# A change to a kernel

A Trainium2 kernel in raw Bass. Each change is traced through the code before it is run; then its result is given, and at the end why.

## The inputs

From the reference program:

~~~python
D_MODEL = 1024
BATCH = 1
SEQ = 2048
DEPTH = 1
MLA_HEADS = 8
MLA_Q_RANK = 256
MLA_KV_RANK = 128
MLA_NOPE_DIM = 64
MLA_ROPE_DIM = 32
MLA_QK_DIM = MLA_NOPE_DIM + MLA_ROPE_DIM
MLA_V_DIM = 64
MLA_WIDTH = MLA_HEADS * MLA_V_DIM
DSA_HEADS = 8
DSA_KV_HEADS = 2
DSA_HEAD_DIM = 64
DSA_WIDTH = DSA_HEADS * DSA_HEAD_DIM
DSA_ROT_DIM = DSA_HEAD_DIM // 4
IDX_HEADS = 8
IDX_DIM = 32
IDX_ROT_DIM = IDX_DIM // 4
INDEX_TOPK_MAX = 256
ROPE_THETA = 500000.0
Q_BLOCK = 128
NORM_EPS = 1e-6
IN_SPLITS = (
    MLA_Q_RANK, MLA_KV_RANK, MLA_ROPE_DIM, MLA_WIDTH,
    DSA_HEADS * DSA_HEAD_DIM, DSA_KV_HEADS * DSA_HEAD_DIM,
    DSA_KV_HEADS * DSA_HEAD_DIM, DSA_WIDTH,
    IDX_HEADS * IDX_DIM, IDX_DIM, IDX_HEADS,
    D_MODEL, D_MODEL,
)
D_IN = sum(IN_SPLITS)
N_MIXERS = 4
EPS = 1e-6
NEG = -1e30
BIG = 1e30
T5_BUCKETS = 32
T5_MAX_DIST = 128
ATTN_HEADS = 16
HEAD_DIM = D_MODEL // ATTN_HEADS
KV_HEADS = 4
GQA = ATTN_HEADS // KV_HEADS
SWA_WINDOW = 128
RWKV_HEAD = 64
def setup_inputs(seed=0):
    out = dict(first_inputs(seed))
    for name, value in second_inputs(seed + 1).items():
        if name != "x":
            out[name + "_2"] = value
    return out
def setup_inputs(seed=0):
    import zlib
    import numpy as np
    out = dict(_drawn_inputs(seed))
    spreads = {}
    factors = {'norm_gain': 8.0,
     'b_merge': 8.0,
     'mla_q_norm': 8.0,
     'mla_kv_norm': 8.0,
     'mla_q_gain': 8.0,
     'mla_k_gain': 8.0,
     'dsa_q_gain': 8.0,
     'dsa_k_gain': 8.0,
     'norm_g_2': 5.798,
     'a_sinks_2': 64.0}
    for name, (base, spread) in spreads.items():
        noise = np.random.default_rng([zlib.crc32(name.encode()), seed]).standard_normal(out[name].shape)
        drawn = base * np.exp(spread * noise) if base else spread * noise
        out[name] = __import__('jax').numpy.asarray(drawn.astype(out[name].dtype))
    for name, factor in factors.items():
        out[name] = (out[name] * factor).astype(out[name].dtype)
    return out
~~~

## The kernel

This version passes the check below. Parts that the changes do not touch are left out, as marked.

~~~python
import math
from contextlib import ExitStack
import numpy as np
import concourse.bass as bass
from concourse import mybir
from concourse.alu_op_type import AluOpType as ALU
F32 = mybir.dt.float32
F32R = mybir.dt.float32r
BF16 = mybir.dt.bfloat16
I32 = mybir.dt.int32
ACT = mybir.ActivationFunctionType
AX = mybir.AxisListType
P = 128
T = 2048
NT = T // P
D = 1024
KD = D // P
GT = 512
# ... lines 19 to 22 left out
HD = 64
KV = 2
# ... lines 25 to 32 left out
WH, WKV, WG = 16, 4, 4
# ... lines 34 to 37 left out
    def __init__(self, nc):
        self.nc, self.live = nc, []
# ... lines 40 to 44 left out
    def end_stage(self):
        self.nc.clear_and_free_semaphores(self.live)
        self.nc.all_engine_barrier()
        self.live = []
class Space:
    def __init__(self, nc, *ranges):
        self.nc, self.ranges = nc, [list(r) for r in ranges]
    def __call__(self, name, shape, dtype=F32):
        size = -(-math.prod(shape[1:]) * (2 if dtype == BF16 else 4) // 32) * 32
        for r in self.ranges:
            if r[1] - r[0] >= size:
                r[0] += size
                return self.nc.alloc_sbuf_tensor_at(name, shape, dtype, offset=r[0] - size)
        raise ValueError(f"no room for {name}")
# ... lines 59 to 91 left out
def stage_front(nc, sem, ident, a, h_dram, qkT, qbT, kbT, qiT, kiT, va, vb, wi, bias, mla):
# ... lines 93 to 99 left out
    with ExitStack() as c:
        sb = lambda n, s, d=F32: c.enter_context(nc.sbuf_tensor(f"b_{n}", s, d))
# ... lines 102 to 112 left out
        ch = sb("ch", [P, 3, P], F32R)
# ... lines 114 to 119 left out
        junk = sb("junk", [P, D], BF16)
# ... lines 121 to 129 left out
        ss, ms, sd, rs = (sb(n, [P, NT]) for n in ("ss", "ms", "sd", "rs"))
# ... lines 131 to 139 left out
        raw = [qk[:].rearrange("p a n -> p (a n)")[:, x * D:(x + 1) * D] for x in range(3)] + [
            sq[:, x * D:(x + 1) * D] for x in range(2)]
        slots = len(raw)
# ... lines 143 to 148 left out
        w_in = sem("b_w_in", n_raw)
        x_in, h_stored = sem("b_x_in", 2), sem("b_h_stored", 2)
# ... lines 151 to 162 left out
        rows = lambda t: slice(t * P, (t + 1) * P)
# ... lines 164 to 169 left out
        def is_turned(eng, use):
            eng.wait_ge(turned, ring[use] + 1)
# ... lines 172 to 400 left out
        def _(dve):
# ... lines 402 to 411 left out
            def turn(use):
# ... lines 413 to 415 left out
                if kind == "X":
                    dve.wait_ge(x_hi, 2 * t + j + 1)
                    for x in range(4):
                        k = 4 * j + x
                        last = nc.vector.scalar_tensor_tensor(
# ... lines 421 to 427 left out
                else:
                    z = place(t, j)
                    dve.wait_ge(t_hi, z + 1)
                    for r0, x0, x1 in turned_parts(j):
                        last = nc.vector.tensor_tensor(tl[0:r0, z % S, x0:x1], src[0:r0, x0:x1],
# ... lines 433 to 532 left out
        def _(pool):
# ... lines 534 to 592 left out
            def gains(t):
# ... lines 594 to 596 left out
                for n in range(2):
                    x = heads(t)[:, H * n:H * n + H]
                    last = g.tensor_tensor(x, x, qk_gain[:, n].unsqueeze(1).broadcast_to([P, H, QK]), ALU.mult)
# ... lines 600 to 709 left out
class Attention:
# ... lines 711 to 731 left out
    def sync_unit(self, sp, n): ...
# ... lines 733 to 735 left out
def schedule(units, behind, lead, output_late, batched):
    steps, late = [], []
    blocks = 0
    for n in range(len(units) + behind):
        m = n - behind
        s_steps = []
        if n < len(units):
            for s in range(4):
                keys = units[n]["keys"][s]
# ... lines 745 to 774 left out
def stage_attention(nc, sem, tag, ident, layer, space):
    units = layer.units
    R, S = layer.depth, layer.split_ring
    steps = schedule(units, R - 1, layer.lead, layer.output_late,
                     layer.batched)
    n_b = [sum(len(u["blocks"]) for u in units[:n]) for n in range(len(units) + 1)]
    A = layer.score_banks
# ... lines 782 to 784 left out
    with ExitStack() as c:
        sb = lambda n, s, d=F32: space(f"{tag}_{n}", s, d)
        probs = [layer.place_probs(space, r) for r in range(R)]
# ... lines 788 to 796 left out
        lower = sb("lower", [HD, GT])
        ot = sb("ot", [HD, 2, GT])
        p_s = c.enter_context(nc.psum_tensor(f"{tag}_p_s", [P, A, GT], F32))
        p_t = c.enter_context(nc.psum_tensor(f"{tag}_p_t", [P, B, GT], F32))
        p_o = c.enter_context(nc.psum_tensor(f"{tag}_p_o", [P, 2, GT], F32))
        scored, moved, shifted, exped, turned, hi_done, lo_done, multiplied, inverted, inv_turned, spread_done, weighed, out_done = (
            sem(f"{tag}_{n}") for n in ("scored", "moved", "shifted", "exped", "turned", "hi_done",
                                        "lo_done", "multiplied", "inverted", "inv_turned", "spread_done",
                                        "weighed", "out_done"))
        stored, lowered = sem(f"{tag}_stored", 2), sem(f"{tag}_lowered")
# ... lines 807 to 813 stand in the diff
            ahead = layer.ahead
            for n in range(ahead):
                layer.load(sp, n)
            for n in range(len(units)):
                if n + ahead < len(units):
                    layer.load(sp, n + ahead)
                if n >= 1:
                    sp.wait_ge(out_done, n)
                    sp.dma_start(layer.store(n - 1), ot[:, (n - 1) % 2]).then_inc(stored[(n - 1) % 2], 16)
                layer.sync_unit(sp, n)
            n = len(units) - 1
            sp.wait_ge(out_done, n + 1)
            sp.dma_start(layer.store(n), ot[:, n % 2]).then_inc(stored[n % 2], 16)
            for p in range(2):
                sp.wait_ge(stored[p], 16 * len(range(p, len(units), 2)))
            layer.sync_end(sp)
        @block.tensor
        def _(pe):
# ... lines 832 to 864 left out
            for step in steps:
                if step[0] == "S":
                    _, n, s, ch, k0, w, last = step
# ... lines 868 to 897 left out
        def _(dve):
            layer.dve_start(dve)
            i = 0
            for step in steps:
                if step[0] == "S":
                    _, n, s, ch, k0, w, last = step
# ... lines 904 to 1004 left out
class Mla(Attention):
    scale = QK ** -0.5
    tag = "mla"
    def __init__(self, nc, qkT, va, oT, bias_job, at, lo_odd):
        self.nc, self.qkT, self.va, self.oT, self.bias_job, self.at = nc, qkT, va, oT, bias_job, at
        self.of = [(h, NG - 1 - g if h % 2 else g) for h in range(H) for g in range(NG)]
        self.units = [dict(keys=[P * (NG * g + s + 1) for s in range(4)],
                           blocks=[(j, max(0, j - 4 * g)) for j in range(4 * g + 4)])
                      for _, g in self.of]
        pairs = {("hi", 0): at, ("hi", 1): at + 7 * H_HALF // 4, ("lo", 0): at + H_HALF, ("lo", 1): lo_odd}
        self.q, self.k = ([[nc.alloc_sbuf_tensor_at(f"mla_{x}_{half}{p}", [QK, T], F32R,
                                                    offset=pairs[half, p] + H_HALF // 8 * z) for p in range(2)]
                           for half in ("hi", "lo")] for z, x in enumerate("qk"))
        self.v = nc.alloc_sbuf_tensor_at("mla_v", [P, 2, NT, P], F32R, offset=at + H_HALF // 4)
        self.first_in = [nc.alloc_semaphore(name=f"mla_first_in{g}") for g in range(NG)]
    def place_probs(self, space, r):
        return self.nc.alloc_sbuf_tensor_at(f"mla_probs{r}", [P, 4, T], F32,
                                            offset=self.at + (5 * r + 2) * H_HALF // 4 - r * H_HALF // 2)
    def setup(self, nc, sem, space, sems):
        sb = lambda n, s, d=F32: space(f"mla_{n}", s, d)
        self.sems = sems
# ... lines 1026 to 1040 left out
    def sync_unit(self, sp, n):
        if n % NG == 2 and n // NG < self.bias_job.pieces:
            self.bias_job.store(sp, n // NG)
        if n == NG * (H - 3):
            self.index_in.load_first(sp)
        if n == NG * (H - 1):
            sp.wait_ge(self.sems["multiplied"], self.sems["n_b"][n])
            self.index_in.load_h(sp, 0)
# ... lines 1049 to 1053 left out
    def load_unit(self, sp, n):
        h, g = n // NG, n % NG
        p = h % 2
        if h == 0:
            at, blocks = slice(g * GT, (g + 1) * GT), slice(4 * g, 4 * g + 4)
            done = self.first_in[g]
# ... lines 1060 to 1065 left out
        for half in range(2):
# ... lines 1067 to 1094 left out
WIDE = 2 * GT
# ... lines 1096 to 1100 left out
H_HALF = NT * KD * P * 4
# ... lines 1102 to 1108 left out
    keys = lambda t: P * (t + 1)
# ... lines 1110 to 1114 left out
    steps, given = [("W", 0), ("W", 1)], 0
# ... lines 1116 to 1131 left out
        before, after = tiles[n - 1] if n else None, tiles[n - 2] if n >= 2 else None
# ... lines 1133 to 1143 left out
        done = 0
# ... lines 1145 to 1158 left out
class IndexInputs:
    def __init__(self, nc, space, at, qiT, kiT, wi, h_dram, w_in, b_merge):
        self.nc, self.qiT, self.kiT, self.wi, self.h_dram, self.w_in, self.b_merge = (
            nc, qiT, kiT, wi, h_dram, w_in, b_merge)
        self.hT = [nc.alloc_sbuf_tensor_at(f"i_hT_{n}", [P, NT, KD, P], F32R, offset=at + H_HALF * x)
                   for x, n in enumerate(("hi", "lo"))]
        sb = lambda n, s, d=F32: space(f"i_{n}", s, d)
        self.q = sb("q", [P, 2, H, P], F32R)
        self.k = sb("k", [P, T], F32R)
        self.w = sb("w", [P, NT, H])
        self.bias_m = sb("bias_m", [P, 16])
        self.ws = sb("ws", [P, KD, P])
        self.k_in, self.bias_in, self.w_loaded = (nc.alloc_semaphore(name=f"i_{n}")
                                                  for n in ("k_in", "bias_in", "w_loaded"))
        self.q_in, self.h_in = ([nc.alloc_semaphore(name=f"i_{n}{x}") for x in range(count)]
                                for n, count in (("q_in", 2), ("h_in", NG)))
    def load_h(self, sp, g):
        s = slice(4 * g, 4 * g + 4)
        for half in range(2):
            sp.dma_start(self.hT[half][:, s].rearrange("p t k n -> p t (k n)").bitcast(F32), self.h_dram[half, :, s])\
                .then_inc(self.h_in[g], 16)
    def load_w(self, sp, n):
        c0 = gate_chunks()[n][0]
        sp.dma_start(self.ws[:], self.w_in[:, c0:c0 + P].rearrange("(k p) n -> p k n", p=P))\
            .then_inc(self.w_loaded, 16)
# ... lines 1184 to 1189 left out
    def load_first(self, sp):
        self.load_w(sp, 0)
        self.load_q(sp, 0, self.q_in[0])
        sp.dma_start(self.w[:], self.wi.rearrange("(t p) h -> p t h", p=P)).then_inc(self.k_in, 16)
        for r in range(4):
            sp.dma_start(self.k[IDX * r:IDX * (r + 1)].bitcast(F32), self.kiT[r % 2]).then_inc(self.k_in, 16)
        self.load_q(sp, 1, self.q_in[1])
        sp.dma_start(self.bias_m[:], self.b_merge.rearrange("(j p) -> p j", p=P),
                     allow_slow_non_contiguous=True).then_inc(self.bias_in, 16)
def stage_index(nc, sem, ident, given, space, mask, gates, after):
    with ExitStack() as c:
        sb = lambda n, s, d=F32: space(f"i_{n}", s, d)
# ... lines 1202 to 1228 left out
        p_s = c.enter_context(nc.psum_tensor("i_p_s", [P, 2, WIDE], F32))
        p_l = c.enter_context(nc.psum_tensor("i_p_l", [P, GT], F32))
        p_g = c.enter_context(nc.psum_tensor("i_p_g", [P, 3, GT], F32))
        stored, w_hi, w_split, filled, evacuated = (
            sem(f"i_{n}") for n in ("stored", "w_hi", "w_split", "filled", "evacuated"))
# ... lines 1234 to 1241 left out
        tiles = index_tiles()
# ... lines 1243 to 1309 left out
        def _(act):
            act.wait_ge(bias_in, 16)
            n = 0
            for step in steps:
# ... lines 1314 to 1321 left out
                elif step[0] == "H":
                    _, t, i = step
                    x, keys = place[t], P * (t + 1)
# ... lines 1325 to 1349 left out
        def _(pool):
            nc.gpsimd.iota(steps8[:], pattern=[[1, 8]], base=0, channel_multiplier=0,
                           allow_small_or_imprecise_dtypes=True).then_inc(consts, 1)
            def fix(t):
                keys = P * (t + 1)
# ... lines 1355 to 1367 left out
            def mask_future(t):
                keys = P * (t + 1)
# ... lines 1370 to 1399 left out
        def _(dve):
# ... lines 1401 to 1405 left out
            for step in steps:
# ... lines 1407 to 1415 left out
                x, keys = place[t], P * (t + 1)
# ... lines 1417 to 1489 left out
class Dsa(Attention):
    scale = HD ** -0.5
    tag = "dsa"
    def __init__(self, nc, qbT, kbT, vb, mask, oT, early, late):
        self.nc, self.qbT, self.kbT, self.vb, self.mask, self.oT = nc, qbT, kbT, vb, mask, oT
        self.k_hi = early("dsa_k_hi", [P, KV, T], F32R)
        self.q = early("dsa_q", [P, 2, H, P], F32R)
        self.m = early("dsa_mask", [P, 2, T], BF16)
        self.k_lo = late("dsa_k_lo", [P, KV, T], F32R)
        self.v = late("dsa_v", [P, NT, KV, P], F32R)
        self.q_in, self.m_in, self.kv_in = ([nc.alloc_semaphore(name=f"dsa_{n}{x}") for x in range(count)]
                                            for n, count in (("q_in", 2), ("m_in", 2), ("kv_in", 2)))
        self.units = [dict(keys=[P * (t + 1)] * 4, blocks=[(j, 0) for j in range(t + 1)])
                      for t in range(NT) for g in range(KV)]
    def setup(self, nc, sem, space, sems):
        self.sems = sems
# ... lines 1506 to 1512 left out
        for x, at in enumerate(self.pieces):
# ... lines 1514 to 1516 left out
    def load_keys(self, sp, x, dst, half):
        at = self.pieces[x]
        src = self.kbT[half].rearrange("(g d) t -> d g t", d=HD)[:, :, at]
        for rows in (slice(0, HD), slice(HD, P)):
            sp.dma_start(dst[rows, :, at].bitcast(F32), src).then_inc(self.kv_in[x], 16)
    def load(self, sp, n):
# ... lines 1523 to 1525 left out
        sp.wait_ge(self.sems["moved"], self.sems["n_s"][KV * (t - 1)])
        self.load_queries(sp, t)
    def load_queries(self, sp, t):
        at, keys = slice(t * P, (t + 1) * P), P * (t + 1)
        for half in range(2):
# ... lines 1531 to 1533 left out
        sp.dma_start(self.m[:, t % 2, 0:keys], self.mask[at, 0:keys]).then_inc(self.m_in[t % 2], 16)
    def wait_scores(self, pe, n):
        t = n // KV
        pe.wait_ge(self.q_in[t % 2], 32 * (t // 2 + 1))
# ... lines 1538 to 1543 stand in the diff
        t, g = n // KV, n % KV
        q = self.q[:, t % 2, 4 * g + s]
        self.nc.tensor.matmul(out, q, self.k_hi[:, g, k0:k0 + w], start=True, stop=False)
        return self.nc.tensor.matmul(out, q, self.k_lo[:, g, k0:k0 + w], start=False, stop=True)
    def bias(self, n, s, k0, w):
        return self.m[:, n // KV % 2, k0:k0 + w]
    def values(self, n, j):
        return self.v[:, j, n % KV]
    def store(self, n):
        t, g = n // KV, n % KV
        rows = self.oT[g * 4 * HD:(g + 1) * 4 * HD, t * P:(t + 1) * P]
# ... lines 1555 to 1565 left out
class BiasJob:
    pieces = 4
    def __init__(self, nc, ctx, one_hot, table, spread):
        self.nc, self.one_hot, self.table, self.spread = nc, one_hot, table, spread
        self.row = ctx.enter_context(nc.sbuf_tensor("t_row", [WH, 3 * P], F32))
    def start(self, sem, ctx, ps):
        sb = lambda n, s: ctx.enter_context(self.nc.sbuf_tensor(f"t_{n}", s, F32))
# ... lines 1573 to 1591 left out
        self.stored = sem("t_stored")
# ... lines 1593 to 1600 left out
CHUNKS = 3
# ... lines 1602 to 1619 left out
class FinalInputs:
    def __init__(self, nc, at, band, w_z, hT, oT):
        self.w_z, self.hT, self.oT, self.gain = w_z, hT, oT, band.gain
        self.zh, self.zl = (nc.alloc_sbuf_tensor_at(f"f_z{half}", [P, KD, D], F32R, offset=at + 2 * BAND_W * x)
                            for x, half in enumerate("hl"))
        self.hs = nc.alloc_sbuf_tensor_at("f_hs", [P, 2, 2, KD, 2 * P], F32R, offset=at + 4 * BAND_W)
        self.x = nc.alloc_sbuf_tensor_at("f_x", [P, 2, D], F32, offset=at + 6 * BAND_W)
        self.a = nc.alloc_sbuf_tensor_at("f_a", [P, KD, 2 * P], F32, offset=at + 6 * BAND_W + 8192)
        self.z_in = [nc.alloc_semaphore(name=f"f_z_in{k}") for k in range(KD)]
        self.h_in = [nc.alloc_semaphore(name=f"f_h_in{x}") for x in range(2)]
        self.a_in = nc.alloc_semaphore(name="f_a_in")
# ... lines 1631 to 1633 left out
        for half in range(2):
# ... lines 1635 to 1639 left out
def stage_banded(nc, sem, ident, x1, rs, band, spread, hT, oT, at, final):
# ... lines 1641 to 1646 left out
    ring = {use: r for r, use in enumerate(uses)}
    with ExitStack() as c:
        space = Space(nc, (at + 6 * BAND_W + 8192, nc.sbuf_usable_end))
        sb = lambda n, s, d=F32: space(f"win_{n}", s, d)
        wh, wl, xt, gain, sink, x_in, const_in = (band.wh, band.wl, band.xt, band.gain, band.sink, band.x_in,
                                                  band.const_in)
# ... lines 1653 to 1669 stand in the diff
        inv = sb("inv", [P, 3, 4])
        p_p = c.enter_context(nc.psum_tensor("win_p_p", [P, 2, GT], F32))
        p_t = c.enter_context(nc.psum_tensor("win_p_t", [P, 3, GT], F32))
        p_s = c.enter_context(nc.psum_tensor("win_p_s", [P, 2, 2, 2 * P], F32))
        p_o = c.enter_context(nc.psum_tensor("win_p_o", [P, GT], F32))
        w_in_done = sem("win_w_in", KD // 2)
        x_stored, stored = (sem(f"win_{n}", 2) for n in ("x_stored", "stored"))
        z_hi, z_lo = sem("win_z_hi"), sem("win_z_lo")
        released = sem("win_released", 3)
        (bias_in, w_hi, w_split, x_hi, projected, k_dup, v_hi, q_hi, evacuated, turned, k_hi,
         scored, moved, shifted, sink_shifted, exped, p_hi, multiplied, summed, inverted, x_normed, normed, lowered,
         out_done) = (
            sem(f"win_{n}") for n in
            ("bias_in", "w_hi", "w_split", "x_hi", "projected", "k_dup", "v_hi", "q_hi",
             "evacuated", "turned", "k_hi", "scored", "moved", "shifted", "sink_shifted", "exped", "p_hi",
# ... lines 1685 to 1694 stand in the diff
        def is_turned(eng, use):
            eng.wait_ge(turned, ring[use] + 1)
        @block.sync
        def _(sp):
            def load_x(t):
                if t >= 2:
                    is_turned(sp, ("X", t - 2, 1))
                band.load_x(sp, t)
            for n in range(KD // 2):
                sp.dma_start(raw[n], band.w_qkv[late * KD // 2 + n]).then_inc(w_in_done[n], 16)
            z_after = {52: (0, 1), 58: (2,), 59: (3, 4), 60: (5,), 61: (6, 7)}
            for m in range(2 * WKV + UNITS):
# ... lines 1707 to 1710 left out
                if u >= 0:
                    t, g = divmod(u, WKV)
                    sp.wait_ge(out_done, u + 1)
                    sp.dma_start(oT[g * 4 * HD:(g + 1) * 4 * HD, t * P:(t + 1) * P].rearrange("(h d) t -> d h t", d=HD),
                                 ot[0:HD, u % 2].rearrange("p (h t) -> p h t", t=P)).then_inc(stored[u % 2], 16)
# ... lines 1716 to 1782 left out
        def _(pe):
# ... lines 1784 to 1800 left out
            def project(t, ch, part):
# ... lines 1802 to 1808 left out
                for k in (2 * part, 2 * part + 1):
                    if t == 0 and ch == late:
                        pe.wait_ge(w_split, k + 1)
                    last = mm3(nc.tensor, p_p[:, use % 2], (xh[:, t % 2, k], xl[:, t % 2, k]),
                               (wh[ch][:, k], wl[ch][:, k]), start=k == 0, stop=k == KD - 1)
                if part == 3:
                    last.then_inc(projected, 1)
            def score(u):
# ... lines 1817 to 1836 stand in the diff
                pe.wait_ge(normed, u + 1)
                if r >= 3:
                    pe.wait_ge(released[r % 3], r // 3)
                for x in range(4):
                    last = nc.tensor.transpose(p_t[:, r % 3, x * P:(x + 1) * P],
                                               probs[:, u % 3, x, j * P:(j + 1) * P], ident[:])
                last.then_inc(turned, 1)
            def values(u):
                t, g = divmod(u, WKV)
                blocks = [(1, t % 4)] if t == 0 else [(0, (t - 1) % 4), (1, t % 4)]
                pe.wait_ge(evacuated, CHUNKS * t + 1)
                if u >= 1:
                    pe.wait_ge(out_done, u)
# ... lines 1850 to 1872 left out
        def _(act):
            def evacuate(t, ch):
                use = CHUNKS * t + ch
                act.wait_ge(projected, use + 1)
# ... lines 1877 to 1883 stand in the diff
                    last.then_inc(k_dup, 1)
                    if t >= 4:
                        act.wait_ge(multiplied, WKV * (t - 2))
# ... lines 1887 to 1894 stand in the diff
                kind, t, j = use
                r = ring[use]
                src = p_t[:, r % 3].rearrange("p (a t) -> p a t", t=P)
                if kind == "Q" and j % 2:
                    return
                is_turned(act, use)
                if kind == "X":
                    if t >= 2:
                        act.wait_ge(projected, CHUNKS * (t - 1))
                        act.wait_ge(x_stored[t % 2], 32 * (t // 2))
                    nc.scalar.activation(xh[:, t % 2, 4 * j:4 * j + 4], src, ACT.Copy).then_inc(x_hi, 1)
# ... lines 1906 to 1912 stand in the diff
                    nc.scalar.activation(qT[:, 4 * j:4 * j + 4], src, ACT.Copy).then_inc(released[r % 3], 1)
            def round_probs(u, j):
                r, z = ring["B", u, j], block_index(u, j)
                is_turned(act, ("B", u, j))
                if u >= 2:
                    act.wait_ge(multiplied, u - 1)
                nc.scalar.activation(th[:, z % 3], p_t[:, r % 3].rearrange("p (a t) -> p a t", t=P),
                                     ACT.Copy).then_inc(p_hi, 1)
            def exponentials(u, half):
# ... lines 1922 to 1927 left out
                for x in (2 * half, 2 * half + 1):
                    y = probs[:, u % 3, x, first_key(u):]
                    nc.scalar.activation(y, y, ACT.Exp, bias=shift[:, u % 3, x:x + 1], scale=BAND_SCALE,
# ... lines 1931 to 1939 stand in the diff
            def round_z(k):
                if k == 0:
                    act.wait_ge(projected, CHUNKS * NT)
                act.wait_ge(final.z_in[k], 16)
                nc.scalar.activation(final.zh[:, k], final.x[:, k % 2], ACT.Copy,
                                     scale=gain[:, k:k + 1]).then_inc(z_hi, 1)
            for k in range(KD):
                act.wait_ge(w_in_done[k // 2], 16)
                nc.scalar.activation(wh[late][:, k], raw_of(k), ACT.Copy, scale=gain[:, k:k + 1]).then_inc(w_hi, 1)
# ... lines 1949 to 1964 left out
        def _(dve):
            def evacuate(t, ch):
# ... lines 1967 to 1971 left out
                else:
                    dve.wait_ge(q_hi, 2 * t + ch)
                    src, hi, lo = p, qs[:, ch - 1, :, 0:HD], qs[:, ch - 1, :, HD:P]
                nc.vector.tensor_tensor(lo, src.rearrange("p (h d) -> p h d", d=HD), hi.bitcast(F32),
                                        ALU.subtract).then_inc(evacuated, 1)
            def turn(use):
# ... lines 1978 to 1980 left out
                done = released[r % 3]
                if kind == "X":
                    s = slice(4 * j, 4 * j + 4)
                    dve.wait_ge(x_hi, 2 * t + j + 1)
                    nc.vector.tensor_tensor(xl[:, t % 2, s], src, xh[:, t % 2, s].bitcast(F32),
# ... lines 1986 to 1993 stand in the diff
                        dve.wait_ge(scored, 2 * (WKV * (t - 1) + j) + 2)
                    nc.vector.tensor_copy(qT[:, 4 * j:4 * j + 4], src).then_inc(done, 1)
            def split_probs(u, j):
                r, z = ring["B", u, j], block_index(u, j)
                dve.wait_ge(p_hi, z + 1)
                nc.vector.tensor_tensor(tl[:, z % 3], p_t[:, r % 3].rearrange("p (a t) -> p a t", t=P),
                                        th[:, z % 3].bitcast(F32), ALU.subtract).then_inc(released[r % 3], 1)
            def largest(u):
                g, k0 = u % WKV, first_key(u)
# ... lines 2003 to 2021 left out
                    dve.wait_ge(normed, u - 2)
                nc.vector.reciprocal(inv[:, u % 3], total[:, u % 3]).then_inc(inverted, 1)
            def join(u):
# ... lines 2025 to 2031 stand in the diff
            nc.vector.tensor_scalar(sink8[:], sink[:], 1 / BAND_SCALE, None, ALU.mult)
            dve.drain()
            def split_z(k):
                dve.wait_ge(z_hi, k + 1)
                nc.vector.scalar_tensor_tensor(out=final.zl[:, k], in0=final.x[:, k % 2], scalar=gain[:, k:k + 1],
                                               in1=final.zh[:, k].bitcast(F32), op0=ALU.mult,
                                               op1=ALU.subtract).then_inc(z_lo, 1)
            for k in range(KD):
                dve.wait_ge(w_hi, k + 1)
                nc.vector.scalar_tensor_tensor(out=wl[late][:, k], in0=raw_of(k), scalar=gain[:, k:k + 1],
                                               in1=wh[late][:, k].bitcast(F32), op0=ALU.mult,
                                               op1=ALU.subtract).then_inc(w_split, 1)
# ... lines 2044 to 2061 left out
BAND_W = 16384
class BandInputs:
    def __init__(self, nc, ctx, at, x1, gain, sinks, w_qkv):
        self.x1, self.gain_dram, self.sinks, self.w_qkv = x1, gain, sinks, w_qkv
        self.gain = ctx.enter_context(nc.sbuf_tensor("win_gain", [P, KD], F32))
        self.sink = ctx.enter_context(nc.sbuf_tensor("win_sink", [P, WH], F32))
        self.wh, self.wl = ([nc.alloc_sbuf_tensor_at(f"win_w{half}{ch}", [P, KD, GT], F32R,
                                                     offset=at + BAND_W * (2 * ch + x)) for ch in range(CHUNKS)]
                            for x, half in enumerate("hl"))
        self.xt = nc.alloc_sbuf_tensor_at("win_xt", [P, 2, D], F32, offset=at + 2 * CHUNKS * BAND_W)
        self.const_in = nc.alloc_semaphore(name="win_const_in")
        self.x_in = [nc.alloc_semaphore(name=f"win_x_in{x}") for x in range(2)]
    def load_consts(self, sp):
        sp.dma_start(self.gain[:], self.gain_dram).then_inc(self.const_in, 16)
# ... lines 2076 to 2092 stand in the diff
        wh = sb("wh", [P, KD, D], F32R)
        wl = sb("wl", [P, KD, D], F32R)
# ... lines 2095 to 2109 stand in the diff
                                    "a_lo", "filled", "added", "squared", "meaned", "rooted"))
# ... lines 2111 to 2117 stand in the diff
        def halves_of(n):
            if n < KD:
                return tuple(y[:, n].rearrange("p x k f -> p (x k f)") for y in (bh, bl))
            return wh[:, n - KD], wl[:, n - KD]
        @block.sync
        def _(sp):
# ... lines 2124 to 2138 stand in the diff
                    sp.wait_ge(summed, 2 * n - 2)
                for y in range(2):
                    r = 1024 * (y + 1) + 2 * q * P
                    sp.dma_start(m[:, n % 2, y], gates[r:r + 2 * P].rearrange("(f p) t -> p f t", p=P)[:, :, tok(g)])\
                        .then_inc(m_in[n % 2], 16)
            def load_x(t):
                if t >= 2:
                    sp.wait_ge(stored[t % 2], 16 * (t // 2))
                    sp.wait_ge(squared, t - 1)
                sp.dma_start(x[:, t % 2], residual[rows(t), :]).then_inc(x_in[t % 2], 16)
            def store(t):
                sp.wait_ge(added, t + 1)
# ... lines 2151 to 2163 stand in the diff
                if n < KD + 6:
                    load_m(n - KD + 2)
            band.load_consts(sp)
# ... lines 2167 to 2169 left out
            for g in range(2, n_groups + 1):
# ... lines 2171 to 2174 left out
                if g == n_groups:
                    sp.wait_ge(o_lo, 2 * n_groups)
# ... lines 2177 to 2289 left out
        def _(dve):
# ... lines 2291 to 2314 left out
            def add(t):
# ... lines 2316 to 2362 left out
def stage_final(nc, sem, given, x1, w_out, final_gain, out, at):
    GO = 2 * P
    n_groups = T // GO
    BANKS = KD // 2
    with ExitStack() as c:
        space = Space(nc, (at + 6 * BAND_W + 16384, nc.sbuf_usable_end))
        sb = lambda n, s, d=F32: space(f"f_{n}", s, d)
# ... lines 2370 to 2376 left out
        junk = sb("junk", [P, D], BF16)
# ... lines 2378 to 2380 left out
        w_in = sem("f_w_in", KD)
        r_in, stored = (sem(f"f_{n}", 2) for n in ("r_in", "stored"))
# ... lines 2383 to 2387 left out
        rows = lambda t: slice(t * P, (t + 1) * P)
        raw = [x[:, 0], x[:, 1], f_gain[:]]
        slots = len(raw)
# ... lines 2391 to 2503 left out
        def _(dve):
# ... lines 2505 to 2509 left out
            def add(t):
# ... lines 2511 to 2537 left out
def program(nc, a, out):
    with ExitStack() as c:
        sem = Sems(nc)
        dram = lambda n, *s, d=F32: nc.dram_tensor(f"scratch_{n}", s, d).ap()
        gates = dram("gates", 3072, T)
# ... lines 2543 to 2547 left out
        oaT, obT = dram("oaT", H * HD, T), dram("obT", H * HD, T)
        x1 = dram("x1", T, D)
        h2T, o2T = dram("h2T", 2, P, KD, T), dram("o2T", WH * HD, T)
        spread = dram("spread", WH, P, 3 * P)
        ident = c.enter_context(nc.sbuf_tensor("ident", [P, P], F32))
        rs = c.enter_context(nc.sbuf_tensor("rs_2", [P, NT], F32))
        with ExitStack() as c1:
            bias = BiasJob(nc, c1, a["one_hot"], a["t5_table_2"], spread)
            at, end = -(-nc.sbuf_base // 64) * 64, nc.sbuf_usable_end
# ... lines 2557 to 2560 left out
            mla = Mla(nc, qkT, va, oaT, bias, at, kept)
            mla.index_in = index_in
            stage_front(nc, sem, ident, a, h_dram, qkT, qbT, kbT, qiT, kiT, va, vb, wi, bias, mla)
            sem.end_stage()
            stage_attention(nc, sem, "mla", ident, mla, Space(nc, (kept + H_HALF // 4, end)))
            sem.end_stage()
        piece = H_HALF // 4
        dsa = Dsa(nc, qbT, kbT, vb, mask, obT, Space(nc, (at, at + piece), (at + H_HALF, at + H_HALF + piece)),
# ... lines 2569 to 2584 stand in the diff
        stage_final(nc, sem, final, x1, a["a_w_out_2"][0], a["final_g_2"], out[0], at)
        sem.end_stage()
def front_layouts(given):
    by_part = lambda x, n: np.ascontiguousarray(x.reshape(n, P).T)
    w = given["w_in"][0]
    packed = np.zeros((3, KD, P, GT), w.dtype)
    for part, (columns, _) in enumerate(PARTS):
        for c0, n, at in columns:
            packed[part, :, :, at:at + n] = w[:, c0:c0 + n].reshape(KD, P, n)
# ... lines 2594 to 2603 left out
_INS = ["x", "positions", "norm_gain", "w_in", "b_merge", "mla_q_norm", "mla_w_uq", "mla_kv_norm",
# ... lines 2605 to 2607 left out
def kernel(**inputs):
# ... lines 2609 to 2611 left out
    given = {name: np.ascontiguousarray(inputs[name]) for name in _INS}
# ... lines 2613 to 2623 left out
~~~

## The check

Each version is built for the chip and then run in the instruction-level simulator with its race detector on. The run must end, and the outputs must be finite and agree with the reference within bounds. A version can fail by a data race, a semaphore race, a deadlock, NaN or inf, wrong values, a read of memory that it has not written, or a refusal by the build. The simulator fills memory that was never written with NaN and refuses most reads of bytes that still belong to an earlier tile.

## Change 1, to the kernel above

~~~diff
--- before.py
+++ after.py
@@ -807,7 +807,7 @@
         n_s = [sum(-(-k // GT) for u in units[:n] for k in u["keys"]) for n in range(len(units) + 1)]
         output_read = weighed if layer.packed else out_done
         layer.setup(nc, sem, space, dict(exped=exped, inverted=inverted, multiplied=multiplied, moved=moved,
-                                            lo_done=lo_done, n_b=n_b, n_s=n_s))
+                                            lo_done=lo_done, n_b=n_b, n_s=n_s, stored=stored))
         block = c.enter_context(nc.Block())
         @block.sync
         def _(sp):
@@ -1538,6 +1538,11 @@
         if n in (0, 4 * KV):
             pe.wait_ge(self.kv_in[n // (4 * KV)], 16 * 5)
     def wait_values(self, pe, n): ...
+    def sync_unit(self, sp, n):
+        if n == 4 * KV:
+            for p in range(2):
+                sp.wait_ge(self.sems["stored"][p], 16 * KV)
+            self.merge_in.load_first(sp)
     def wait_bias(self, dve, n, s):
         dve.wait_ge(self.m_in[n // KV % 2], 16 * (n // KV // 2 + 1))
     def scores(self, out, n, s, k0, w):
@@ -1653,17 +1658,17 @@
         xh = sb("xh", [P, 2, KD, P], F32R)
         xl = sb("xl", [P, 2, KD, P], F32R)
         b = sb("bias", [P, WH, 2 * P])
-        kd = sb("kd", [P, WKV, 2, HD])
         qs = sb("qs", [P, 2, KD, P], F32R)
         qT = sb("qT", [P, WH, P], F32R)
-        kh = sb("kh", [P, WKV, 3, P], F32R)
-        kl = sb("kl", [P, WKV, 3, P], F32R)
+        kd = qs[:, 0, 0:WKV].bitcast(F32).rearrange("p g (a d) -> p g a d", a=2)
+        kh = sb("kh", [P, WKV, 4, P], F32R)
+        kl = sb("kl", [P, WKV, 4, P], F32R)
         v = sb("v", [P, 4, WKV, P], F32R)
         probs = sb("probs", [P, 3, 4, 2 * P])
         th = sb("th", [P, 3, 4, P], F32R)
         tl = sb("tl", [P, 3, 4, P], F32R)
         ot = sb("ot", [P, 2, GT])
-        lower = sb("lower", [P, 2, GT])
+        lower = sb("lower", [P, GT])
         sink8 = sb("sink8", [P, WH])
         maxes, shift, sink_arg, e_sink, sums, total = (
             sb(n, [P, 3, 4]) for n in ("maxes", "shift", "sink_arg", "e_sink", "sums", "total"))
@@ -1685,10 +1690,10 @@
              "multiplied", "summed", "inverted", "x_normed", "normed", "lowered", "out_done"))
         block = c.enter_context(nc.Block())
         last_slot, late = 12 * NT + 2, CHUNKS - 1
-        raw = [probs[:, x].rearrange("p h k -> p (h k)") for x in range(3)] + [
-            x[:].rearrange("p a n -> p (a n)") for x in (ot, lower)]
+        raw = [probs[:, x].rearrange("p h k -> p (h k)") for x in range(3)] + [ot[:].rearrange("p a n -> p (a n)")]
         raw_of = lambda k: raw[k // 2][:, k % 2 * GT:(k % 2 + 1) * GT]
         tile_of = lambda u: u // WKV
+        slots_of = lambda t: ([3] if t >= 3 else []) + [0] if t % 3 == 0 else [t % 3]
         first_key = lambda u: P if tile_of(u) == 0 else 0
         def free(eng, use):
             eng.wait_ge(released[ring[use] % 3], ring[use] // 3 + 1)
@@ -1817,20 +1822,15 @@
                 t, g = divmod(u, WKV)
                 free(pe, ("K", t, 0))
                 free(pe, ("Q", t, g))
-                tiles = [t % 3] if t == 0 else [(t - 1) % 3, t % 3]
+                keys, slots = (slice(P, 2 * P), slice(0, 1)) if t == 0 else (
+                    slice(0, 2 * P), slice((t - 1) % 3, (t - 1) % 3 + 2))
                 for half in range(2):
                     if u >= 1:
                         pe.wait_ge(moved, 4 * (u - 1) + 2 * half + 2)
                     for x in (2 * half, 2 * half + 1):
-                        q, out = qT[:, 4 * g + x], p_s[:, half, x % 2]
-                        if len(tiles) == 2 and tiles[1]:
-                            nc.tensor.matmul(out, q, kh[:, g, tiles[0]:tiles[1] + 1], start=True, stop=False)
-                            last = nc.tensor.matmul(out, q, kl[:, g, tiles[0]:tiles[1] + 1], start=False, stop=True)
-                            continue
-                        for y, slot in enumerate(reversed(tiles)):
-                            part = out[:, P - y * P:2 * P - y * P]
-                            nc.tensor.matmul(part, q, kh[:, g, slot], start=True, stop=False)
-                            last = nc.tensor.matmul(part, q, kl[:, g, slot], start=False, stop=True)
+                        q, out = qT[:, 4 * g + x], p_s[:, half, x % 2, keys]
+                        nc.tensor.matmul(out, q, kh[:, g, slots], start=True, stop=False)
+                        last = nc.tensor.matmul(out, q, kl[:, g, slots], start=False, stop=True)
                     last.then_inc(scored, 1)
             def turn_probs(u, j):
                 r = ring["B", u, j]
@@ -1877,7 +1877,7 @@
                 p = p_p[:, use % 2]
                 if ch == 0:
                     if t >= 1:
-                        is_turned(act, ("K", t - 1, 0))
+                        is_turned(act, ("Q", t - 1, 1))
                     keys = p[:, 0:4 * HD].rearrange("p (g d) -> p g d", d=HD)
                     for copy in range(2):
                         last = nc.scalar.activation(kd[:, :, copy], keys, ACT.Copy)
@@ -1887,8 +1887,10 @@
                     nc.scalar.activation(v[:, t % 4, :, 0:HD], p[:, 4 * HD:].rearrange("p (g d) -> p g d", d=HD),
                                          ACT.Copy).then_inc(v_hi, 1)
                     return
-                if t >= 1:
-                    is_turned(act, ("Q", t - 1, 2 * ch - 1))
+                if ch == 1:
+                    is_turned(act, ("K", t, 0))
+                elif t >= 1:
+                    is_turned(act, ("Q", t - 1, 3))
                 nc.scalar.activation(qs[:, ch - 1, :, 0:HD], p.rearrange("p (h d) -> p h d", d=HD),
                                      ACT.Copy).then_inc(q_hi, 1)
             def turn(use):
@@ -1906,7 +1908,9 @@
                 elif kind == "K":
                     if t >= 3:
                         act.wait_ge(scored, 2 * WKV * (t - 1))
-                    nc.scalar.activation(kh[:, :, t % 3], src, ACT.Copy).then_inc(k_hi, 1)
+                    for slot in slots_of(t):
+                        last = nc.scalar.activation(kh[:, :, slot], src, ACT.Copy)
+                    last.then_inc(k_hi, 1)
                 else:
                     if t >= 1:
                         act.wait_ge(scored, 2 * (WKV * (t - 1) + j) + 2)
@@ -1931,9 +1935,9 @@
                                          accum_out=sums[:, u % 3, x:x + 1]).then_inc(exped, 1)
             def lower_half(u):
                 act.wait_ge(multiplied, u + 1)
-                if u >= 2:
-                    act.wait_ge(out_done, u - 1)
-                nc.scalar.activation(lower[0:HD, u % 2], p_o[HD:P], ACT.Copy).then_inc(lowered, 1)
+                if u >= 1:
+                    act.wait_ge(out_done, u)
+                nc.scalar.activation(lower[0:HD], p_o[HD:P], ACT.Copy).then_inc(lowered, 1)
             turn(("X", 0, 0))
             turn(("X", 0, 1))
             act.wait_ge(const_in, 32)
@@ -1986,8 +1990,9 @@
                                             ALU.subtract).then_inc(done, 1)
                 elif kind == "K":
                     dve.wait_ge(k_hi, t + 1)
-                    nc.vector.tensor_tensor(kl[:, :, t % 3], src, kh[:, :, t % 3].bitcast(F32),
-                                            ALU.subtract).then_inc(done, 1)
+                    for slot in slots_of(t):
+                        last = nc.vector.tensor_tensor(kl[:, :, slot], src, kh[:, :, slot].bitcast(F32), ALU.subtract)
+                    last.then_inc(done, 1)
                 elif j % 2:
                     is_turned(dve, use)
                     if t >= 1:
@@ -2025,7 +2030,7 @@
                 dve.wait_ge(lowered, u + 1)
                 if u >= 2:
                     dve.wait_ge(stored[u % 2], 16 * (u // 2))
-                nc.vector.tensor_tensor(ot[0:HD, u % 2], p_o[0:HD], lower[0:HD, u % 2], ALU.add).then_inc(out_done, 1)
+                nc.vector.tensor_tensor(ot[0:HD, u % 2], p_o[0:HD], lower[0:HD], ALU.add).then_inc(out_done, 1)
             for use in (("X", 0, 0), ("X", 0, 1)):
                 turn(use)
             dve.wait_ge(const_in, 32)
@@ -2076,17 +2081,42 @@
         sp.dma_start(self.sink[:], self.sinks.partition_broadcast(P)).then_inc(self.const_in, 16)
     def load_x(self, sp, t):
         sp.dma_start(self.xt[:, t % 2], self.x1[t * P:(t + 1) * P, :]).then_inc(self.x_in[t % 2], 16)
-def stage_merge(nc, sem, oaT, obT, gates, w_branch, w_out, residual, out, rs, at, band):
+class MergeInputs:
+    def __init__(self, nc, at, oaT, obT, gates, w_branch):
+        self.sources, self.gates, self.w_branch = (oaT, obT), gates, w_branch
+        self.o, self.gate = (nc.alloc_sbuf_tensor_at(f"m_{n}", [P, 2, 4, 2 * P], F32, offset=at + 8192 * x)
+                             for x, n in enumerate(("o", "gate")))
+        self.x = nc.alloc_sbuf_tensor_at("m_x", [P, 2, D], F32, offset=at + 16384)
+        self.junk = nc.alloc_sbuf_tensor_at("m_junk", [P, D], F32, offset=at + 24576)
+        self.raw = [self.x[:, 0], self.x[:, 1], self.junk[:]]
+        self.o_in = [nc.alloc_semaphore(name=f"m_o_in{x}") for x in range(2)]
+        self.w_in = [nc.alloc_semaphore(name=f"m_w_in{x}") for x in range(2 * KD)]
+    def load_o(self, sp, g, y):
+        at = slice(g * 2 * P, (g + 1) * 2 * P)
+        sp.dma_start(self.o[:, y], self.sources[y].rearrange("(k p) t -> p k t", p=P)[:, :, at])\
+            .then_inc(self.o_in[y], 16)
+        sp.dma_start(self.gate[:, y], self.gates[y * 512:(y + 1) * 512].rearrange("(k p) t -> p k t", p=P)[:, :, at])\
+            .then_inc(self.o_in[y], 16)
+    def load_branch(self, sp, n):
+        sp.dma_start(self.raw[n % len(self.raw)], self.w_branch[n]).then_inc(self.w_in[n], 16)
+    def load_first(self, sp):
+        self.load_branch(sp, 0)
+        for y in range(2):
+            self.load_o(sp, 0, y)
+        for n in range(1, len(self.raw)):
+            self.load_branch(sp, n)
+def stage_merge(nc, sem, given, gates, w_out, residual, out, rs, at, band):
     GO = 2 * P
     n_groups = T // GO
     KO = 4
     with ExitStack() as c:
-        space = Space(nc, (at, nc.sbuf_usable_end))
+        space = Space(nc, (at, at + 5 * BAND_W), (at + 6 * BAND_W, at + 11 * BAND_W), (at + 5 * BAND_W, at + 6 * BAND_W),
+                      (at + 11 * BAND_W + 28672, nc.sbuf_usable_end))
+        o, gate, x, junk, raw, o_in, w_in = (given.o, given.gate, given.x, given.junk, given.raw, given.o_in,
+                                             given.w_in)
         sb = lambda n, s, d=F32: space(f"m_{n}", s, d)
         bh = sb("bh", [P, KD, 2, KO, P], F32R)
         bl = sb("bl", [P, KD, 2, KO, P], F32R)
-        o = sb("o", [P, 2, KO, GO])
-        gate = sb("gate", [P, 2, KO, GO])
         oh = sb("oh", [P, 2, KO, GO], F32R)
         ol = sb("ol", [P, 2, KO, GO], F32R)
         m = sb("m", [P, 2, 2, 2, GO])
@@ -2095,15 +2125,12 @@
         merged = sb("merged", [P, KD, GO])
         ah = sb("ah", [P, KD, GO], F32R)
         al = sb("al", [P, KD, GO], F32R)
-        x = sb("x", [P, 2, D])
-        junk = sb("junk", [P, D])
         ss, ms, sd = (sb(n, [P, NT]) for n in ("ss", "ms", "sd"))
         p_b = c.enter_context(nc.psum_tensor("m_p_b", [P, 4, 2, GO], F32))
         p_y = c.enter_context(nc.psum_tensor("m_p_y", [P, 2, 2, GT], F32))
-        w_in = sem("m_w_in", 2 * KD)
         n_band = 2 * KD // 2
         band_in, band_hi, band_lo = sem("m_band_in", n_band), sem("m_band_hi"), sem("m_band_lo")
-        o_in, m_in, x_in, stored = (sem(f"m_{n}", 2) for n in ("o_in", "m_in", "x_in", "stored"))
+        m_in, x_in, stored = (sem(f"m_{n}", 2) for n in ("m_in", "x_in", "stored"))
         (w_hi, w_lo, gated, o_hi, o_lo, branched, weighed, summed, a_hi, a_lo, filled, added, squared, meaned,
          rooted) = (
             sem(f"m_{n}") for n in ("w_hi", "w_lo", "gated", "o_hi", "o_lo", "branched", "weighed", "summed", "a_hi",
@@ -2111,7 +2138,6 @@
         block = c.enter_context(nc.Block())
         rows = lambda t: slice(t * P, (t + 1) * P)
         tok = lambda g: slice(g * GO, (g + 1) * GO)
-        raw = [x[:, 0], x[:, 1], junk[:]]
         slots = len(raw)
         band_raw = [y.rearrange("p k t -> p (k t)") for y in (o[:, 0], o[:, 1], gate[:, 0], gate[:, 1])]
         band_part = lambda n: band_raw[n // 2 % 4][:, n % 2 * GT:(n % 2 + 1) * GT]
@@ -2124,15 +2150,14 @@
             def load_w(n):
                 if n >= slots:
                     sp.wait_ge(w_lo, n - slots + 1)
-                src = w_branch[n] if n < KD else w_out[rows(n - KD), :]
-                sp.dma_start(raw[n % slots], src).then_inc(w_in[n], 16)
+                if n < KD:
+                    given.load_branch(sp, n)
+                else:
+                    sp.dma_start(raw[n % slots], w_out[rows(n - KD), :]).then_inc(w_in[n], 16)
             def load_o(g):
-                for y, src in enumerate((oaT, obT)):
-                    if g >= 1:
-                        sp.wait_ge(o_lo, 2 * g - 1 + y)
-                    sp.dma_start(o[:, y], src.rearrange("(k p) t -> p k t", p=P)[:, :, tok(g)]).then_inc(o_in[y], 16)
-                    sp.dma_start(gate[:, y], gates[y * 512:(y + 1) * 512].rearrange("(k p) t -> p k t", p=P)
-                                 [:, :, tok(g)]).then_inc(o_in[y], 16)
+                for y in range(2):
+                    sp.wait_ge(o_lo, 2 * g - 1 + y)
+                    given.load_o(sp, g, y)
             def load_m(n):
                 g, q = divmod(n, 4)
                 if n >= 2:
@@ -2151,13 +2176,11 @@
                 sp.dma_start(out[rows(t), :], x[:, t % 2]).then_inc(stored[t % 2], 16)
             def load_band(n):
                 sp.dma_start(band_raw[n % 4], band.w_qkv[n]).then_inc(band_in[n], 16)
-            load_w(0)
-            load_o(0)
             load_m(0)
-            for n in range(1, KD):
+            load_m(1)
+            for n in range(slots, KD):
                 load_w(n)
-                if n == 3:
-                    load_m(1)
+                if n == slots:
                     load_o(1)
             for n in range(KD, 2 * KD):
                 load_w(n)
@@ -2569,16 +2592,18 @@
                   Space(nc, (at + piece, at + 2 * piece), (at + H_HALF + piece, at + H_HALF + 2 * piece)))
         stage_index(nc, sem, ident, index_in, Space(nc, (kept, end)), mask, gates, dsa)
         sem.end_stage()
-        stage_attention(nc, sem, "dsa", ident, dsa,
-                        Space(nc, (at + 2 * piece, at + H_HALF), (at + H_HALF + 2 * piece, end)))
-        sem.end_stage()
+        dsa_space = Space(nc, (at + 2 * piece, at + H_HALF), (at + H_HALF + 2 * piece, end))
         w_in, qkv = a["a_w_in_2"][0], (WH + 2 * WKV) * HD
         band_space = c.enter_context(ExitStack())
         band = BandInputs(nc, band_space, -(-(nc.sbuf_base + 128) // 64) * 64, x1, a["norm_g_2_p"], a["a_sinks_2"][0],
                           a["w_qkv_p"])
         at = -(-nc.sbuf_base // 64) * 64
+        merge_in = MergeInputs(nc, at + 11 * BAND_W, oaT, obT, gates, a["w_branch_p"])
         final = FinalInputs(nc, at, band, w_in[:, qkv:qkv + D], h2T, o2T)
-        stage_merge(nc, sem, oaT, obT, gates, a["w_branch_p"], a["w_out"][0], a["x"][0], x1, rs, at, band)
+        dsa.merge_in = merge_in
+        stage_attention(nc, sem, "dsa", ident, dsa, dsa_space)
+        sem.end_stage()
+        stage_merge(nc, sem, merge_in, gates, a["w_out"][0], a["x"][0], x1, rs, at, band)
         sem.end_stage()
         stage_banded(nc, sem, ident, x1, rs, band, spread, h2T, o2T, at, final)
         sem.end_stage()
~~~

### Trace

1. Hunks, in order.
   - `stored` joins the dict given to `layer.setup`.
   - `Dsa.sync_unit` is new: at n = 8 it waits on `stored` and issues the first merge loads.
   - Banded buffers: `kd` becomes a view of `qs`, `kh`/`kl` go from 3 to 4 slots, and `lower` loses its ring.
   - `raw` drops to four entries, and `slots_of` is new.
   - `score` always issues one matmul pair.
   - `evacuate` waits change, K rounding and splitting loop over slots, and `lower_half` and `join` follow the single `lower`.
   - `MergeInputs` holds `o`, `gate`, `x`, `junk`, `o_in` and `w_in`. `stage_merge` gets a four-range Space and fewer first loads.
   - `program` builds band, merge and final inputs before the DSA stage.

2. Does `sync_unit(8)` read obT before it is stored? `load_o(0, 1)` reads columns 0 to 255, which are tiles 0 and 1, so units 0 to 3. Units 0 and 2 raise `stored[0]`, units 1 and 3 raise `stored[1]`. The wait is `16 * KV` = 32 on each, exactly two stores per parity. oaT and the gates belong to earlier stages, which end in `end_stage`.

3. Can a later store's increments fill that 32? By unit 8, stores 4 to 7 have been issued too. The Trainium skill's DMA page warns that two DMAs in flight on one semaphore can pass a threshold early. Store 4 is issued only after `wait_ge(out_done, 5)`. Unit 4 writes `ot[:, 0]`, the slot that store 2 reads, so its out_done must follow `stored[0]` reaching 32. The attention line with that wait is left out; the banded twin prints it as `dve.wait_ge(stored[u % 2], 16 * (u // 2))`. The two-slot `ot` ring needs it in any case.

4. Are the new merge semaphores cleared under the loads? They come from `nc.alloc_semaphore`, and `end_stage` clears only `self.live`. Their counts survive into the merge stage, whose consumers wait on `w_in[n]` and `o_in[y]` as before.

5. Merge layout, with BAND_W = 16384, relative to `at`.
   - Range 1 (0 to 81920): bh 0, bl 32768, oh 65536, ol 73728; full.
   - Range 2 (98304 to 180224): m 98304, wh 106496, wl 139264, merged 172032; full.
   - Range 3 (81920 to 98304): ah and al.
   - The tail, from 208896, holds ss, ms and sd, 64 bytes each.
   - `MergeInputs`: o 180224, gate 188416, x 196608, junk 204800 to 208896.
   The old total is 65536 + 16384 + 16384 + 8192 + 65536 + 24576 + 12288 + 192 = 209088, and the new end is also 208896 + 192. Space is unchanged. bh and bl keep the first 4·BAND_W, where band chunks 0 and 1 later land, and m keeps the place of `band.xt`.

6. Do the early loads hit a live DSA tile? They write about `at` + 180224 to 208896, inside the second DSA range that starts at 98304 and runs to `end`. First fit fills from the bottom. H_HALF is 65536, so the first range holds 32768 bytes, one [P, 4, T] probs. The second range has roughly 80 KiB below the loads, less the difference between the two `at` values. The depth, the rings and the rest of the allocations are left out, so the total cannot be formed; the printed lines show no overlap. This stays open.

7. SP order in merge. Branch loads 0 to 2 and o/gate of group 0 are already issued. `load_m(0)` and `load_m(1)` take no wait, since n < 2. `load_w(3)` waits w_lo ≥ 1, then `load_o(1)` waits o_lo 1 and 2. The old loop also reached `load_o(1)` at n = 3, after `load_w(3)`. No new cycle there.

8. `slots_of`: the conditional binds last, so t = 0 gives [0], t = 1 gives [1], t = 2 gives [2], t = 3 gives [3, 0], t = 4 gives [1], t = 15 gives [3, 0]. `score` reads slots 0 to 1 at t = 1, 1 to 2 at t = 2, 2 to 3 at t = 3, 0 to 1 at t = 4, and 2 to 3 at t = 15. Each pair holds tiles t−1 and t in order. At t = 0 only slot 0 goes to the upper 128 columns. Every slot read has been written.

9. K overwrite. ACT waits `scored` ≥ 8(t−1), meaning tiles up to t−2 are scored. At t = 6 slot 3 was last read by tile 3 and slot 0 by tile 4; both are covered. At t = 4 slot 1 was last read by tile 2, also covered. `k_hi` rises once, on the last copy; the skill's PSUM page gives ScalarE and VectorE strict FIFO queues. DVE reads the p_t bank only after `k_hi`, and releases it on its last subtraction.

10. `kd` is `qs[:, 0, 0:4]`: [P, 4, 128] viewed as [P, 4, 2, 64], 2048 bytes, matching the old tensor. Its neighbours are the hi and lo query halves. Before rewriting it for tile t, ACT waits Q(t−1, 1), so the transposes that read `qs[:, 0]` are past, provided j = 0 precedes j = 1 in the ring. Chunk 1 of tile t then waits K(t), the reader of `kd`. DVE's lo half waits `q_hi`, so it follows as well. Chunk 2 waits Q(t−1, 3).

11. Can the new K(t) wait deadlock? ACT holds chunk 1 until PE turns K(t), which needs `k_dup` from ACT's chunk 0, already issued, and a free p_t slot. PE may project chunks 1 and 2 meanwhile, since p_p has two banks and chunk 2 needs only chunk 0 evacuated. A cycle arises if PE projects the next tile's chunk 0 before K(t), or if ACT must still free an earlier ring slot. The ring and the issue orders are left out, and nothing printed forms the cycle.

12. `lower`: ACT waits out_done ≥ u, which is the join of u−1, the last reader. PE's `values(u)` already waits out_done ≥ u, so `multiplied` implies it and no cycle is added. `raw` needs KD//2 = 4 entries: three probs slots and `ot`, 1024 elements each. kh and kl gain 2048 bytes each, while kd and lower give up 2048 each, so banded space is level.

13. Matmul operands: two groups share one p_s bank, one completed before the next starts. Finished columns keep their data, as the skill's PSUM page says of `first_mm`.

14. Weighing: every printed access closes. The riskiest new access is the obT read during DSA, closed by `sp.wait_ge(self.sems["stored"][p], 16 * KV)`. What remains is the unseen DSA footprint under the merge buffers, which would show as a race, and the unseen issue order around K(t), which would hang. Neither follows from the printed lines, so the forecast is a pass.

Verdict before the run: it passes the check (chance of passing: 75 in 100).

### Result

The version passed the check. It also gave the right result on a Trainium2 chip.

## Why change 1 passed

A near version read memory that it had not written, or went out of bounds:

~~~text
RuntimeError: Attempt to read data for sbuf tensor dsa_k_lo_14410 (id: 91) accessed memory that's potentially conflicting with
  - dsa_probs0_21388 (line 57, 
~~~

From that version to this one:

~~~diff
--- before.py
+++ after.py
@@ -2593,4 +2593,5 @@
         stage_index(nc, sem, ident, index_in, Space(nc, (kept, end)), mask, gates, dsa)
         sem.end_stage()
+        dsa_space = Space(nc, (at + 2 * piece, at + H_HALF), (at + H_HALF + 2 * piece, end))
         w_in, qkv = a["a_w_in_2"][0], (WH + 2 * WKV) * HD
         band_space = c.enter_context(ExitStack())
@@ -2601,6 +2602,5 @@
         final = FinalInputs(nc, at, band, w_in[:, qkv:qkv + D], h2T, o2T)
         dsa.merge_in = merge_in
-        stage_attention(nc, sem, "dsa", ident, dsa,
-                        Space(nc, (at + 2 * piece, at + H_HALF), (at + H_HALF + 2 * piece, end)))
+        stage_attention(nc, sem, "dsa", ident, dsa, dsa_space)
         sem.end_stage()
         stage_merge(nc, sem, merge_in, gates, a["w_out"][0], a["x"][0], x1, rs, at, band)
~~~

The riskiest place is the rebinding of `at` in `program`. `Dsa` takes its early and late ranges from the first `at`, computed after `BiasJob` allocated `t_row` (3 × 128 × 4 = 1536 bytes per partition). Once `c1` has closed and `BandInputs` has added 32 + 64 bytes, `at = -(-nc.sbuf_base // 64) * 64` gives a lower value, likely by about 1440 bytes.

This change moves that rebinding ahead of `stage_attention`. `dsa_space = Space(nc, (at + 2 * piece, at + H_HALF), ...)` stands before it, so the DSA stage still uses the old base.

The near version built the same `Space` after the rebinding. `dsa_k_lo` is KV × T × 4 = 16384 bytes, exactly `piece`, and ends at the old `at + 2 * piece`. `dsa_probs0` then began at the lower `at + 2 * piece`, over its tail. The message names that pair: a read of `dsa_k_lo` conflicting with `dsa_probs0`.

The rule comes from code and message: ranges laid end to end from one base and live together can overlap unless they are formed from the same value of it. The other main risk, the early obT read, is held by `sp.wait_ge(self.sems["stored"][p], 16 * KV)`: two stores per parity, 32 each.

The trace in hindsight. The forecast was right, but the trace closed other risks and missed the one that the near version met. Step 6 came closest: it mentions "the difference between the two `at` values", yet uses it only to shrink the 80 KiB below the merge buffers, and never asks which value `dsa_space` captures. Step 3 rests on an unprinted wait for the DSA output ring, step 6 on the unprinted DSA allocations, and step 11 on the unprinted ring order; the pass settles steps 6 and 11 for this kernel as run, with no overlap and no hang.

To carry over. When a change moves a line that rebinds a base address, check for each Python expression that uses the name whether it is evaluated before or after the rebinding, and compare it with the buffers already placed from the old value.
